# A change to a kernel

A Trainium2 kernel in raw Bass. Each change is traced through the code before it is run; then its result is given, and at the end why.

## The inputs

From the reference program:

~~~python
D_MODEL = 2048
BATCH = 1
SEQ = 256
DEPTH = 1
CHUNK = 64
EPS = 1e-6
A_HEADS = 8
A_DK = 128
A_DV = 128
A_CONV = 4
A_QK = A_HEADS * A_DK
A_V = A_HEADS * A_DV
B_HEADS = 4
B_DK = 128
B_DV = 256
B_GATE_RANK = 16
B_GATE_NORM = 16.0
B_QK = B_HEADS * B_DK
B_V = B_HEADS * B_DV
N_GROUPS = 4
EXP_PER_GROUP = 8
N_EXPERTS = N_GROUPS * EXP_PER_GROUP
TOPK_IN_GROUP = 2
D_FF_EXPERT = 512
ROW_BLOCK = 128
IN_SPLITS = (A_QK, A_QK, A_V, A_V, A_HEADS, A_HEADS,
             B_QK, B_QK, B_V, B_V, B_GATE_RANK, D_MODEL, D_MODEL)
IN_COLS = 2 * A_QK + 2 * A_V + 2 * A_HEADS + 2 * B_QK + 2 * B_V + B_GATE_RANK + 2 * D_MODEL
kernel_name = "hybrid_gdn_gla_hiermoe_block"
_drawn_inputs = setup_inputs
def setup_inputs(seed: int = 0) -> dict:
    key = jax.random.key(seed)
    ks = jax.random.split(key, 24)
    L, D = DEPTH, D_MODEL
    nrm = jax.random.normal
    dt = jnp.exp(jax.random.uniform(ks[4], (L, A_HEADS)) * (jnp.log(0.1) - jnp.log(0.001)) + jnp.log(0.001))
    return {
        "x": nrm(ks[0], (BATCH, SEQ, D), jnp.float32),
        "norm_mix": 1.0 + 0.01 * nrm(ks[1], (L, D)),
        "w_in": nrm(ks[2], (L, D, IN_COLS)) * D ** -0.5,
        "conv_a": nrm(ks[3], (L, A_CONV, 2 * A_QK + A_V)) * A_CONV ** -0.5,
        "a_log": jnp.log(jax.random.uniform(ks[5], (L, A_HEADS), minval=1.0, maxval=16.0)),
        "dt_bias": dt + jnp.log(-jnp.expm1(-dt)),
        "a_norm": 1.0 + 0.01 * nrm(ks[6], (L, A_DV)),
        "w_gk2": nrm(ks[7], (L, B_GATE_RANK, B_QK)) * B_GATE_RANK ** -0.5,
        "b_gk": 0.1 * nrm(ks[8], (L, B_QK)),
        "b_norm": 1.0 + 0.01 * nrm(ks[9], (L, B_DV)),
        "w_oa": nrm(ks[10], (L, A_V, D)) * A_V ** -0.5,
        "w_ob": nrm(ks[11], (L, B_V, D)) * B_V ** -0.5,
        "w_out": nrm(ks[12], (L, D, D)) * D ** -0.5,
        "norm_ffn": 1.0 + 0.01 * nrm(ks[13], (L, D)),
        "w_rg": nrm(ks[14], (L, D, N_GROUPS)) * D ** -0.5,
        "b_rg": 0.01 * nrm(ks[15], (L, N_GROUPS)),
        "w_re": nrm(ks[16], (L, D, N_GROUPS, EXP_PER_GROUP)) * D ** -0.5,
        "b_re": 0.01 * nrm(ks[17], (L, N_GROUPS, EXP_PER_GROUP)),
        "w1": nrm(ks[18], (L, N_EXPERTS, D, D_FF_EXPERT)) * D ** -0.5,
        "w3": nrm(ks[19], (L, N_EXPERTS, D, D_FF_EXPERT)) * D ** -0.5,
        "w2": nrm(ks[20], (L, N_EXPERTS, D_FF_EXPERT, D)) * D_FF_EXPERT ** -0.5,
        "norm_final": 1.0 + 0.01 * nrm(ks[21], (D,)),
    }
def setup_inputs(seed=0):
    import zlib
    import numpy as np
    out = dict(_drawn_inputs(seed))
    spreads = {}
    factors = {'norm_mix': 3.005,
     'a_norm': 8.0,
     'b_norm': 4.419,
     'norm_ffn': 3.853,
     'b_rg': 64.0,
     'b_re': 39.336,
     'norm_final': 30.522}
    for name, (base, spread) in spreads.items():
        noise = np.random.default_rng([zlib.crc32(name.encode()), seed]).standard_normal(out[name].shape)
        drawn = base * np.exp(spread * noise) if base else spread * noise
        out[name] = __import__('jax').numpy.asarray(drawn.astype(out[name].dtype))
    for name, factor in factors.items():
        out[name] = (out[name] * factor).astype(out[name].dtype)
    return out
~~~

## The kernel

This version passes the check below. Parts that the changes do not touch are left out, as marked.

~~~python
from contextlib import ExitStack
import concourse.bass as bass
from concourse import mybir
F32 = mybir.dt.float32
F32R = mybir.dt.float32r
I32 = mybir.dt.int32
ALU = mybir.AluOpType
ACT = mybir.ActivationFunctionType
AX = mybir.AxisListType
P = 128
D = 2048
SEQ = 256
NM = SEQ // P
KT = D // P
CB = 512
NC = D // CB
HT = KT // 2
# ... lines 18 to 24 stand in the diff
B_HEADS, B_DK, B_DV, RANK = 4, 128, 256, 16
GATE_NORM = 16.0
GH = 4
NG = A_HEADS // GH
GU = GH * NM
QSCALE = float(A_D) ** -0.5
# ... lines 31 to 44 left out
NE = GROUPS * EPG
FF = 512
FT = FF // P
CAP = 64
PAIRS = NE // 2
# ... lines 50 to 52 left out
BLOCKS = ([("gla", i, C_BQ + CB * i) for i in range(6)]
          + [("gdn0", i, c) for i, c in enumerate((C_AQ, C_AK, C_AV, C_AZ))]
          + [("gdn1", i, c + CB) for i, c in enumerate((C_AQ, C_AK, C_AV))]
          + [("gateB", i, C_MB + CB * i) for i in range(PRE)]
          + [("gdn1", 3, C_AZ + CB)]
          + [("gateA", i, C_MA + CB * i) for i in range(NC)])
RING_A = 3
NSPLIT = 2
RING_M = 16
MS = CT * CB
# ... lines 63 to 68 stand in the diff
             + [f"{w}{b}" for b in LEVELS[1:-1] for w in ("Y", "dU", "dT")]
             + ["Y64", "dU64", "wT", "u0", "S", "v1", "oi", "o", "oaT"])
STEPS = GLA_STEPS + [f"{s}.{g}" for g in range(NG) for s in GDN_STEPS]
FIRST_BLOCKS = 2
SPAN_BLOCKS = [7, 4 + PRE, 1 + NC]
# ... lines 74 to 96 left out
def build(nc, x, norm_mix, w_in, conv_a, a_log, dt_bias, a_norm, w_gk2, b_gk, b_norm, w_oa, w_ob, w_out,
          norm_ffn, w_rg, b_rg, w_re, b_re, w1, w3, w2, norm_final, y):
    x_v = x[0].rearrange("(m p) d -> p m d", p=P)
    y_v = y[0].rearrange("(m p) d -> p m d", p=P)
    win_v = w_in[0].rearrange("(p k) n -> p k n", k=KT)
    wout_v = w_out[0].rearrange("(k p) n -> p k n", p=P)
    woa_v = w_oa[0].rearrange("(k p) n -> p k n", p=P)
    wob_v = w_ob[0].rearrange("(k p) n -> p k n", p=P)
# ... lines 105 to 111 stand in the diff
            if name not in semaphores:
                semaphores[name] = ctx.enter_context(nc.semaphore(name))
            return semaphores[name]
        FREE = 53200
        ARENA = nc.sbuf_base + (-nc.sbuf_base) % 32
        arena = ctx.enter_context(nc.sbuf_tensor("arena", [P, FREE], F32))
        rounds_i = ctx.enter_context(nc.sbuf_tensor("rounds_i", [P, 2], I32))
        def cut(at, size):
            return arena[:, at:at + size], at + size
        def split_tensor(name, at, size):
            t = nc.alloc_sbuf_tensor_at(name, [P, size], F32R, offset=ARENA + 4 * at)
            return t[:, :]
# ... lines 124 to 127 left out
        OAB = H1 + KT * SEQ
        oaT_f, at = cut(OAB, A_HEADS * SEQ)
        obT_f, at = cut(at, A_HEADS * SEQ)
# ... lines 131 to 135 left out
        ringA, at = cut(RA, RING_A * CHUNK)
# ... lines 137 to 145 left out
        ringM = [arena[:, a:a + MS] for a in slot_at]
        consts = at
        x1 = arena[:, OAB:OAB + NM * D].rearrange("p (m d) -> p m d", m=NM)
        at = consts
        ident, at = cut(at, P)
        upT, at = cut(at, P)
        ones, at = cut(at, P)
        iota, at = cut(at, CAP)
# ... lines 154 to 157 left out
        wsm, at = cut(at, KT * (GROUPS + NE))
        cw, at = cut(at, 3 * A_HEADS * TAPS)
        zs, at = cut(at, NM * NSM)
        nmix, at = cut(at, KT)
        nffn, at = cut(at, KT)
        anorm, at = cut(at, 1)
        bnorm, at = cut(at, 2)
        bgk, at = cut(at, B_HEADS)
        alog, at = cut(at, A_HEADS)
        dtb, at = cut(at, A_HEADS)
        half16 = NM * A_HEADS
        beta, at = cut(at, half16)
        gdec, at = cut(at, half16)
        xa, at = cut(at, half16)
        na, at = cut(at, half16)
        gcol, at = cut(at, half16)
        gdif, at = cut(at, half16)
        eg, at = cut(at, half16)
        ekd, at = cut(at, half16)
        bhalf, at = cut(at, half16)
        beg, at = cut(at, half16)
        ss1, at = cut(at, NM)
        rstd, at = cut(at, NM)
        rstdh, at = cut(at, NM)
        ssqk, at = cut(at, 16)
        rqk, at = cut(at, 16)
        rms, at = cut(at, 16)
        rmf, at = cut(at, 16)
        pw, at = cut(at, 16)
        ss2, at = cut(at, NM)
        rstd2, at = cut(at, NM)
        nfft, at = cut(at, KT)
        ssp, at = cut(at, NM * NC)
        brg, at = cut(at, GROUPS)
        bre, at = cut(at, NE)
# ... lines 193 to 196 left out
        at = RM
        Z1_AT = at
        Z1, at = cut(at, 6 * NM * CB)
# ... lines 200 to 221 left out
        def zsl(which, i):
# ... lines 223 to 226 left out
            base = {"gla": Z1, "gdn0": Z0, "gdn1": Z1}[which]
            return base[:, i * NM * CB:(i + 1) * NM * CB].rearrange("p (m n) -> p m n", m=NM)
        at = RM + EARLY_SLOTS * MS
        x1c = []
        for i in range(2):
            t, at = cut(at, CT * SEQ)
            x1c.append(t.rearrange("p (k t) -> p k t", k=CT))
        sqs, at = cut(at, CB)
        assert at <= RA, (at, RA)
        h2, _ = cut(H1, NM * D)
        h2 = h2.rearrange("p (m k c) -> p m k c", m=NM, k=KT)
        at = SPLIT0
        xeT = []
# ... lines 240 to 252 stand in the diff
        Mt, at = cut(at, NM * NE)
        assert at <= consts, (at, consts)
# ... lines 255 to 271 stand in the diff
        tb = arena[:, MRG:MRG + NM * CB].rearrange("p (m n) -> p m n", m=NM)
        tyb = arena[:, MRG + 1024:MRG + 2048].rearrange("p (m n) -> p m n", m=NM)
        psum = ctx.enter_context(nc.psum_tensor("psum", [P, 8 * CB], F32))
        def bank(i, n=CB):
            return psum[:, i * CB:i * CB + n]
        def pair(step):
            return psum[:, (4 + 2 * (STEPS.index(step) % 2)) * CB:(4 + 2 * (STEPS.index(step) % 2)) * CB + 2 * CB]
        def drained(step):
            base, _, g = step.partition(".")
            g = int(g or 0)
            if base[0] == "Y" and base != "Y1":
# ... lines 283 to 296 left out
        def wait(eng, what):
            eng.wait_ge(sem(what[0]), what[1])
# ... lines 299 to 313 left out
        class Splitter:
# ... lines 315 to 329 left out
            def before(self, step, most=CHUNKS):
                i = STEPS.index(step)
                end, last = chunks_before(i), chunks_before(i - 1) if i else 0
# ... lines 333 to 339 left out
        def _(sp):
            sp.dma_start(xs0[:, 0, :], x_v[:, 0, :]).then_inc(sem("x_in0"), 16)
            sp.dma_start(nmix, norm_mix[0].rearrange("(p k) -> p k", k=KT)).then_inc(sem("nmix_in"), 16)
            sp.dma_start(xs0[:, 1, :], x_v[:, 1, :]).then_inc(sem("x_in1"), 16)
            def load(x, src):
                if x >= RING_A:
                    sp.wait_ge(sem("w_lo"), x - RING_A + 1)
# ... lines 347 to 362 left out
            for c in range(NC):
                if c == 1:
                    wait(sp, ("o_lo", 2))
                    for m in range(NM):
                        sp.dma_start(x1[:, m, :], x_v[:, m, :]).then_inc(sem("x_back"), 16)
# ... lines 368 to 371 left out
            def load_pair(pair, n, u, lo, hi, first=False):
                for j in range(lo, hi):
                    part, e = divmod(j, 2)
                    v, q = ((w1_v, w3_v, w2_v)[part // 4], part % 4)
                    slot = (PER_PAIR * u + j) % RING_M
                    if not first:
                        sp.wait_ge(sem("slotM_free"), n * PER_PAIR + (PER_PAIR * u + j + 1))
                    sp.dma_start(ringM[slot], v[bass.ds(pair * 2 + e, 1), :, q * MS:(q + 1) * MS]
                                 .rearrange("a p n -> (a p) n")).then_inc(sem(f"slotM{slot // 2}"), 16)
            wait(sp, ("mT", NC))
            load_pair(0, 0, 0, 0, EARLY_SLOTS, first=True)
            wait(sp, ("w_lo", CHUNKS))
            load_pair(0, 0, 0, EARLY_SLOTS, EARLY_SLOTS + RING_A, first=True)
            wait(sp, ("chunk", CHUNKS))
            load_pair(0, 0, 0, EARLY_SLOTS + RING_A, RING_M - 1, first=True)
            wait(sp, ("ss2", 1))
            wait(sp, ("logits", NC))
            load_pair(0, 0, 0, RING_M - 1, RING_M, first=True)
            wait(sp, ("rounds_ready", 1))
# ... lines 391 to 419 stand in the diff
            def link(ins):
                links[0] += 1
                ins.then_inc(sem("pool_link"), 1)
                pool.wait_ge(sem("pool_link"), links[0])
            nc.gpsimd.memset(ident, 0.0)
            nc.gpsimd.memset(ones, 1.0)
            nc.gpsimd.memset(pw, -0.5)
            link(nc.gpsimd.memset(upT, 1.0))
            nc.gpsimd.affine_select(out=ident, in_=ident, compare_op=ALU.not_equal, fill=1.0, base=0,
                                    pattern=[[-1, P]], channel_multiplier=1).then_inc(sem("ident"), 1)
            link(nc.gpsimd.affine_select(out=upT, in_=upT, compare_op=ALU.is_ge, fill=0.0, base=0,
                                         pattern=[[1, P]], channel_multiplier=-1))
            def small(dst, src, name):
                pool.dma_start(dst, src, allow_slow_non_contiguous=True).then_inc(sem(name), 16)
# ... lines 434 to 446 left out
            def masks(upper):
# ... lines 448 to 450 left out
                for part in range(2):
                    for b in LEVELS:
                        mb = P // (2 * b)
                        if upper:
                            base, st = ((-1000, [[-2 * b, mb], [1000, 2], [0, b]]) if part == 0
                                        else (b - 1, [[2 * b, mb], [0, 2], [0, b]]))
                        else:
                            base, st = ((-b, [[-2 * b, mb], [-1000, 2], [0, b]]) if part == 0
# ... lines 459 to 474 left out
            nc.gpsimd.tensor_tensor(rmf[:, 0:8], rms[:, 0:8], pw[:, 0:8], ALU.pow).then_inc(sem("b_rf"), 1)
            wait(pool, ("attn", len(LEVELS)))
            masks(upper=False)
            for g in range(NG):
# ... lines 479 to 501 left out
                nc.gpsimd.tensor_tensor(rqk, ssqk, pw, ALU.pow).then_inc(sem("rqk"), 1)
# ... lines 503 to 536 left out
            wait(pool, ("ss2", 1))
            link(nc.gpsimd.tensor_scalar(ss2, ss2, 1.0 / D, EPS, ALU.mult, ALU.add))
            nc.gpsimd.tensor_tensor(rstd2, ss2, pw[:, 0:NM], ALU.pow).then_inc(sem("rstd2"), 1)
            wait(pool, ("rounds_ready", 1))
            rounds = pool.value_load(rounds_i[0:1, 0:1], min_val=1, max_val=SEQ // CAP)
# ... lines 542 to 544 left out
            with pool.Fori(0, rounds) as r:
                with pool.Fori(0, PAIRS) as p:
                    n = r * PAIRS + p
                    pool.wait_ge(sem("gath"), n * 4 + 4)
                    pool.wait_ge(sem("combT"), n + 1)
                    for m in range(NM):
                        i = nc.gpsimd.tensor_tensor(
                            s4[:, m], io, pos[:, bass.ds(m * NE + 2 * p, 2)].unsqueeze(2).to_broadcast([P, 2, CAP]),
                            ALU.subtract)
                    pool.drain()
                    nc.gpsimd.tensor_scalar(sel, sel, 0.0, None, ALU.is_equal).then_inc(sem("sel"), 1)
                    pool.wait_ge(sem("sel"), n + 1)
                    for m in range(NM):
                        i = nc.gpsimd.tensor_tensor(
                            g4[:, m], s4[:, m],
                            Wt[:, bass.ds(m * NE + 2 * p, 2)].unsqueeze(2).to_broadcast([P, 2, CAP]), ALU.mult)
                    i.then_inc(sem("selg"), 1)
# ... lines 562 to 578 stand in the diff
                act.wait_ge(sem(f"raw{x % RING_A}"), 16 * (x // RING_A + 1))
                if x >= NSPLIT:
                    act.wait_ge(sem("chunk"), x - NSPLIT + 1)
                nc.scalar.activation(w_hi[x % NSPLIT], ringA[:, x % RING_A, :], ACT.Copy).then_inc(sem("w_hi"), 1)
            def evac(b):
# ... lines 584 to 592 left out
                for m in range(NM):
                    if which in ("gateA", "gateB"):
                        j = nc.scalar.activation(dst[:, m, :], bank(2 * (b % 2) + m), ACT.Tanh,
                                                 scale=rstdh[:, m:m + 1])
                    else:
                        j = nc.scalar.activation(dst[:, m, :], bank(2 * (b % 2) + m), ACT.Copy,
                                                 scale=rstd[:, m:m + 1])
# ... lines 600 to 603 left out
            for m in range(NM):
                act.wait_ge(sem(f"x_in{m}"), 16)
                nc.scalar.activation(Z1[:, m * D:(m + 1) * D], xs0[:, m, :], ACT.Square,
                                     accum_out=ss1[:, m:m + 1]).then_inc(sem("ss1"), 1)
            sp_ = Splitter(high, evac)
            act.wait_ge(sem("nmix_in"), 16)
            for i in range(8):
                act.wait_ge(sem("xTp"), i + 1)
                for k in range(2):
                    j = nc.scalar.activation(hTh[:, 2 * i + k, :], bank(i)[:, k * SEQ:(k + 1) * SEQ], ACT.Copy,
                                             scale=nmix[:, 2 * i + k:2 * i + k + 1])
# ... lines 615 to 627 left out
            nc.scalar.activation(mh(beta), zs3[:, :, 0:A_HEADS], ACT.Tanh, scale=0.5).then_inc(sem("tbeta"), 1)
# ... lines 629 to 648 left out
            nc.scalar.activation(T_["bqT"], pair("bqT"), ACT.Copy, scale=QSCALE).then_inc(sem("bqT"), 1)
            for i, b in enumerate(LEVELS):
# ... lines 651 to 655 left out
                nc.scalar.activation(T_["bE"], T_["bE"], ACT.Exp, scale=1.0 / GATE_NORM).then_inc(sem("bE"), 1)
# ... lines 657 to 660 left out
            nc.scalar.activation(T_["bE"], T_["bE"], ACT.Exp, scale=1.0 / GATE_NORM).then_inc(sem("bE"), 1)
            result("kd")
            nc.scalar.activation(T_["kdtok"], pair("kd")[:, 0:512], ACT.Copy).then_inc(sem("kdtok"), 1)
            result("bS")
            nc.scalar.activation(T_["bS"], pair("bS"), ACT.Copy).then_inc(sem("bS"), 1)
            bg = Z1[:, 4 * 1024:6 * 1024]
            nc.scalar.activation(T_["bth"], bg, ACT.Tanh, scale=0.5).then_inc(sem("bth"), 1)
# ... lines 668 to 674 left out
            nc.scalar.activation(T_["bkT"], T_["bo"][:, 1024:2048], ACT.Square).then_inc(sem("b_sq"), 1)
            for g in range(NG):
# ... lines 677 to 683 left out
                for i, w in ((0, "zqT"), (2, "zvT")):
                    result(w + s)
                    nc.scalar.activation(zg[i][:, :, TAPS - 1:], pair(w + s).rearrange("p (h t) -> p h t", h=GH),
                                         ACT.Copy).then_inc(sem(w), 1)
# ... lines 688 to 690 left out
                for i in range(3):
                    for h in range(GH):
                        j = nc.scalar.activation(c[i].rearrange("p (h t) -> p h t", h=GH)[:, h, :],
                                                 zg[i][:, h, 0:SEQ], ACT.Copy,
                                                 scale=cwv[:, i, g * GH + h, 0:1])
                    j.then_inc(sem("tap0"), 1)
                for i in range(3):
                    sp_.before("ssq" + s, most=2 if i else 3)
                    act.wait_ge(sem("conv"), 3 * g + i + 1)
                    nc.scalar.activation(T_[f"zT{i}"][:, 0:1024], c[i], ACT.Tanh, scale=0.5).then_inc(sem("tconv"), 1)
                wait(act, ("Dn", g + 1))
                nc.scalar.activation(T_["Dm"], T_["Dm"], ACT.Exp, scale=-1.0).then_inc(sem("expD"), 1)
                wait(act, ("DTn", g + 1))
                nc.scalar.activation(T_["DT"], T_["DT"], ACT.Exp).then_inc(sem("expDT"), 1)
                for i in range(2):
                    act.wait_ge(sem("silu"), 3 * g + i + 1)
                    nc.scalar.activation(T_[f"zT{i}"][:, 0:1024], c[i], ACT.Square).then_inc(sem("sq"), 1)
                result("khT" + s)
                nc.scalar.activation(T_["zT1"][:, 0:1024], pair("khT" + s), ACT.Copy).then_inc(sem("khT"), 1)
                for i, b in enumerate(LEVELS[1:]):
                    result(f"Y{b}" + s)
                    nc.scalar.activation(T_["Y"], pair(f"Y{b}" + s), ACT.Copy).then_inc(sem("Y"), 1)
# ... lines 713 to 718 left out
                nc.scalar.activation(T_["T"][:, 0:512], pair("u0" + s)[:, 0:512], ACT.Copy).then_inc(sem("u0"), 1)
                result("S" + s)
                nc.scalar.activation(T_["aS"], pair("S" + s)[:, 0:512], ACT.Copy).then_inc(sem("a_S"), 1)
                result("v1" + s)
                nc.scalar.activation(T_["T"][:, 512:1024], pair("v1" + s)[:, 0:512], ACT.Copy).then_inc(sem("v1"), 1)
                nc.scalar.activation(T_["L1"], Zb[:, 3 * 1024:4 * 1024], ACT.Tanh, scale=0.5).then_inc(sem("tz"), 1)
                sp_.before("o" + s)
                wait(act, ("a_o", g + 1))
                nc.scalar.activation(T_["zT1"][:, 0:1024], T_["Y"], ACT.Square).then_inc(sem("a_sq"), 1)
# ... lines 728 to 730 left out
            for i, o in enumerate((oaT_f, obT_f)):
                nc.scalar.activation(o_hi[i], o, ACT.Copy).then_inc(sem("o_hi"), 1)
            def high_columns(j):
                c = MERGE[j][0]
                act.wait_ge(sem("mTp"), j + 1)
                nc.scalar.activation(hTh[:, CT * c:CT * (c + 1), :].rearrange("p k t -> p (k t)"),
                                     psum[:, 6 * CB:8 * CB], ACT.Copy, scale=0.5).then_inc(sem("mTh"), 1)
# ... lines 738 to 751 left out
            for c in range(NC):
                sp_.follow(min(CH_MERGE + BCH * (c + 1) + 1, CHUNKS))
                act.wait_ge(sem("x1"), 2 * (c + 1))
                for m in range(NM):
                    if c or m:
                        act.wait_ge(sem("sq2"), NM * c + m)
                    nc.scalar.activation(sqs, x1[:, m, c * CB:(c + 1) * CB], ACT.Square,
                                         accum_out=ssp[:, m * NC + c:m * NC + c + 1]).then_inc(sem("sq2"), 1)
# ... lines 760 to 762 left out
            wait(act, ("rstd2", 1))
            for m in range(NM):
                nc.scalar.activation(h2[:, m], x1[:, m, :].rearrange("p (c k) -> p k c", k=KT), ACT.Copy,
                                     scale=rstd2[:, m:m + 1]).then_inc(sem("h2"), 1)
            wait(act, ("r_d", 1))
            nc.scalar.activation(rt["ed"], rt["d"], ACT.Exp).then_inc(sem("r_exp"), 1)
            wait(act, ("r_dm", 1))
            nc.scalar.activation(rt["e2"], rt["dm"], ACT.Exp).then_inc(sem("r_exp"), 1)
            wait(act, ("rounds_ready", 1))
# ... lines 772 to 827 stand in the diff
            def link(ins):
                links[0] += 1
                ins.then_inc(sem("dve_link"), 1)
                dve.wait_ge(sem("dve_link"), links[0])
            tt = nc.vector.tensor_tensor
            ts = nc.vector.tensor_scalar
            stt = nc.vector.scalar_tensor_tensor
            def low(x):
                dve.wait_ge(sem("w_hi"), x + 1)
                tt(w_lo[x % NSPLIT], ringA[:, x % RING_A, :], w_hi[x % NSPLIT].bitcast(F32), ALU.subtract)\
# ... lines 838 to 856 left out
            stt(na, xa, -1.0, xa, ALU.mult, ALU.min).then_inc(sem("na"), 1)
# ... lines 858 to 867 left out
            tt(gdif, pair("gc")[:, half16:2 * half16], gcol, ALU.subtract).then_inc(sem("gcol"), 1)
# ... lines 869 to 873 left out
            tt(b4, pair("gkT").rearrange("p (h t) -> p h t", h=B_HEADS),
               bgk.unsqueeze(2).to_broadcast([P, B_HEADS, SEQ]), ALU.add).then_inc(sem("gkx"), 1)
            dve.wait_ge(sem("gkx"), 1)
            stt(T_["bE"], T_["bT"], -1.0, T_["bT"], ALU.mult, ALU.min).then_inc(sem("gkn"), 1)
# ... lines 878 to 893 left out
            def add_level(i):
# ... lines 895 to 899 left out
                tt(T_["attn"], T_["attn"], T_["btmp"], ALU.add).then_inc(sem("attn"), 1)
                dve.wait_ge(sem("attn"), i + 1)
            for i, b in enumerate(LEVELS):
# ... lines 903 to 911 left out
                tt(eup, bup, ref, ALU.subtract).then_inc(sem("bdist"), 1)
# ... lines 913 to 942 left out
            ts(rms[:, 0:8], rms[:, 0:8], 1.0 / B_DV, EPS, ALU.mult, ALU.add).then_inc(sem("b_ms"), 1)
# ... lines 944 to 952 left out
            for i in range(2):
                result(f"obT{i}")
                for hf in range(2):
                    src = pair(f"obT{i}").rearrange("p (h f t) -> p h f t", h=2, f=2)[:, :, hf, :]
# ... lines 957 to 959 left out
            for g in range(NG):
# ... lines 961 to 983 left out
                for w in range(3):
                    dve.wait_ge(sem("tap0"), 3 * g + w + 1)
                    c4 = c[w].rearrange("p (h t) -> p h t", h=GH)
                    for k in range(1, TAPS):
                        if k < 3:
                            sp_.before("ssq" + s, most=1)
                        for h in range(GH):
                            wk = cwv[:, w, g * GH + h, k:k + 1]
                            src = zg[w][:, h, k:k + SEQ]
# ... lines 993 to 1016 left out
                stt(units(T_["U"]), units(pair("Y1" + s)), -1.0, idb, ALU.mult, ALU.add).then_inc(sem("U"), 1)
                stt(units(T_["T"]), units(T_["gB"]), -1.0, idb, ALU.mult, ALU.add).then_inc(sem("T"), 1)
                for i, b in enumerate(LEVELS[1:]):
# ... lines 1020 to 1023 left out
                    tt(T_["U"], T_["U"], pair(f"dU{b}" + s), ALU.subtract).then_inc(sem("U"), 1)
                    if b != 64:
                        dve.wait_ge(sem("T"), 6 * g + i + 1)
                        tt(T_["T"], T_["T"], pair(f"dT{b}" + s), ALU.subtract).then_inc(sem("T"), 1)
                    sp_.rest()
                result("oi" + s)
                tt(units(T_["inter"], GH), units(pair("oi" + s)[:, 0:512], GH),
                   mh(eg)[:, 1, hs_g].unsqueeze(2).to_broadcast([P, GH, P]), ALU.mult).then_inc(sem("inter"), 1)
# ... lines 1032 to 1039 left out
                nc.vector.reduce_sum(rms[:, 0:8], units(T_["zT1"][:, 0:1024]), axis=AX.X).then_inc(sem("a_ms"), 1)
# ... lines 1041 to 1051 left out
            for i, o in enumerate((oaT_f, obT_f)):
                dve.wait_ge(sem("o_hi"), i + 1)
                tt(o_lo[i], o, o_hi[i].bitcast(F32), ALU.subtract).then_inc(sem("o_lo"), 1)
            def low_columns(j):
                c = MERGE[j][0]
                dve.wait_ge(sem("mTh"), j + 1)
                stt(hTl[:, CT * c:CT * (c + 1), :].rearrange("p k t -> p (k t)"), psum[:, 6 * CB:8 * CB], 0.5,
                    hTh[:, CT * c:CT * (c + 1), :].rearrange("p k t -> p (k t)").bitcast(F32), ALU.mult,
                    ALU.subtract).then_inc(sem("mT"), 1)
            for j, (c, a_at, b_at, end) in enumerate(MERGE):
# ... lines 1062 to 1070 left out
                dve.wait_ge(sem("chunk"), end)
# ... lines 1072 to 1081 left out
                tt(gateA[:, :, cs], gateA[:, :, cs], tyb, ALU.add).then_inc(sem("merged"), 1)
# ... lines 1083 to 1087 left out
            for c in range(NC):
# ... lines 1089 to 1091 left out
                for m in range(NM):
                    if c == 0 and m == 0:
                        dve.wait_ge(sem("x_back"), 16 * NM)
                    tt(x1[:, m, cs], bank(2 * (c % 2) + m), x1[:, m, cs], ALU.add).then_inc(sem("x1"), 1)
            dve.wait_ge(sem("sq2"), NM * NC)
            nc.vector.reduce_sum(ss2, ssp.rearrange("p (m c) -> p m c", m=NM), axis=AX.X).then_inc(sem("ss2"), 1)
            dve.wait_ge(sem("small_in"), SMALL)
            dve.wait_ge(sem("logits"), NC)
# ... lines 1100 to 1111 left out
            wait(dve, ("rstd2", 1))
# ... lines 1113 to 1117 left out
            tt(m_(rt["d"]), m_(rt["lg"]), spread(rt["gm"], GROUPS), ALU.subtract).then_inc(sem("r_d"), 1)
# ... lines 1119 to 1133 left out
            tt(rt["dm"], rt["m2"], rt["m1"], ALU.subtract).then_inc(sem("r_dm"), 1)
# ... lines 1135 to 1151 left out
            tt(mge(Wt), m_(rt["ws"]).unsqueeze(2).to_broadcast([P, NM, GROUPS, EPG]), fg4, ALU.mult)
# ... lines 1153 to 1155 left out
            link(ts(pos, pos, 1.0, None, ALU.subtract))
            link(nc.vector.reduce_max(rt["mx"], bank(2, NE), axis=AX.X))
            ts(rt["c1"], rt["mx"], float(CAP), None, ALU.is_gt)
            ts(rt["c2"], rt["mx"], float(2 * CAP), None, ALU.is_gt)
            link(ts(rt["c3"], rt["mx"], float(3 * CAP), 1.0, ALU.is_gt, ALU.add))
            link(tt(rt["c1"], rt["c1"], rt["c2"], ALU.add))
# ... lines 1162 to 1168 stand in the diff
                    dve.wait_ge(sem("gath"), n * 4 + (b + 5))
                    tt(xeT[u][:, 4 * b:4 * b + 4, :], bank(2 + b % 2).rearrange("p (k s) -> p k s", k=4),
                       nffn[:, 4 * b:4 * b + 4].unsqueeze(2).to_broadcast([P, 4, P]), ALU.mult)\
                        .then_inc(sem("xe"), 1)
            def expert_pair(n, u, more):
                dve.wait_ge(sem("hth"), n + 1)
                stt(hid, hid, 1.0, bank(0), ALU.add, ALU.mult).then_inc(sem("hs"), 1)
                dve.wait_ge(sem("hs"), n + 1)
                dve.wait_ge(sem("slotM_free"), n * PER_PAIR + 2 * RING_M)
# ... lines 1178 to 1208 stand in the diff
            def done(step, ins):
                ins.then_inc(sem(full(step)[0]), 1)
            def open_pair(step):
                i = STEPS.index(step)
                if i >= 2:
                    wait(pe, drained(STEPS[i - 2]))
            def chunk(x, m_banks, lhs, k0, start, stop):
                pe.wait_ge(sem("w_lo"), x + 1)
                wh, wl = w_hi[x % NSPLIT], w_lo[x % NSPLIT]
                for m in range(NM):
                    for k in range(CT):
                        cs, ms = slice(k * CB, (k + 1) * CB), slice(m * P, (m + 1) * P)
# ... lines 1221 to 1233 left out
            pe.wait_ge(sem("ident"), 1)
# ... lines 1235 to 1342 left out
            for j in range(2):
                st = f"obT{j}"
                open_pair(st)
                for h in range(2):
                    for f in range(2):
                        for n in range(NM):
                            src = T_["bo"][:, n * 1024 + (2 * j + h) * B_DV + f * P:][:, 0:P]
# ... lines 1350 to 1471 left out
            def transpose_x1(c):
                pe.wait_ge(sem("x1"), 2 * (c + 1))
                if c:
                    wait(pe, ("x1T", c))
                else:
                    wait(pe, ("gyb", NC))
# ... lines 1478 to 1490 left out
            for c in range(NC):
                if c >= 2:
                    pe.wait_ge(sem("x1"), 2 * (c - 1))
                elif c == 1:
                    pe.wait_ge(sem("gya"), NC)
                else:
                    pe.wait_ge(sem("tb"), NC - PRE)
# ... lines 1498 to 1517 left out
            mm(bank(2, NE), ones, Mt[:, NE:2 * NE], start=False, stop=True).then_inc(sem("ranks"), 1)
            wait(pe, ("rounds_ready", 1))
            wait(pe, ("h2", 2))
            pe.sem_inc(sem("slotM_free"), RING_M)
            pe.sem_inc(sem("gath"), 4)
            pe.sem_inc(sem("combT"), 1)
            pe.sem_inc(sem("xadd"), 8)
            more_rounds = pe.value_load(rounds_i[0:1, 1:2], min_val=0, max_val=SEQ // CAP - 1)
            def gather(n, b, first=False):
                if not first or b >= 2:
                    pe.wait_ge(sem("xe"), n * 4 + (b - 1))
                for k in range(4):
                    for m in range(NM):
                        i = mm(bank(2 + b % 2)[:, k * P:(k + 1) * P], h2[:, m, 4 * b + k, :],
                               sel[:, m * P:(m + 1) * P], start=(m == 0), stop=(m == NM - 1))
                i.then_inc(sem("gath"), 1)
# ... lines 1534 to 1566 stand in the diff
                    pe.wait_ge(sem(f"slotM{at % RING_M // 2}"), it * 96 + 32 * (at // RING_M + 1))
                    return [ringM[at % RING_M + e] for e in range(2)]
                pe.wait_ge(sem("xe"), n * 4 + 4)
                for w in range(2):
                    if w:
                        pe.wait_ge(sem("comb"), n + 1)
                    for q in range(4):
                        src = arrived(8 * w + 2 * q)
# ... lines 1575 to 1579 left out
                        i.then_inc(sem("slotM_free"), 2)
                if more:
                    pe.wait_ge(sem("sel"), n + 2)
                    gather(n + 1, 0)
                pe.wait_ge(sem("hid"), n + 1)
                for t in range(FT):
                    i = tr(bank(0)[:, t * P:(t + 1) * P], hid[:, t::FT], ident)
                i.then_inc(sem("actT"), 1)
                if more:
                    weights_in(n + 1)
# ... lines 1590 to 1597 stand in the diff
                        for e in range(2):
                            i = mm(bank(4 + k)[e * CAP:(e + 1) * CAP, :],
                                   aT[:, t * P + e * CAP:t * P + (e + 1) * CAP], src[e][:, k * CB:(k + 1) * CB],
                                   start=(t == 0), stop=(t == FT - 1))
# ... lines 1602 to 1618 stand in the diff
            weights_in(0)
            with pe.Fori(0, more_rounds * (PAIRS // UNROLL) + (PAIRS // UNROLL - 1)) as i:
                for u in range(UNROLL):
                    expert_pair(i * UNROLL + u, i, u, True)
            end = more_rounds * (PAIRS // UNROLL) + (PAIRS // UNROLL - 1)
            expert_pair(more_rounds * PAIRS + (PAIRS - 2), end, 0, True)
            expert_pair(more_rounds * PAIRS + (PAIRS - 1), end, 1, False)
_INS = ["x", "norm_mix", "w_in", "conv_a", "a_log", "dt_bias", "a_norm", "w_gk2", "b_gk", "b_norm", "w_oa", "w_ob",
        "w_out", "norm_ffn", "w_rg", "b_rg", "w_re", "b_re", "w1", "w3", "w2", "norm_final"]
def kernel(**inputs):
# ... lines 1629 to 1634 left out
    for name in _INS:
        a = _np.ascontiguousarray(inputs[name])
        arrays[f"in_{name}"] = a
        args.append(nc.dram_tensor(f"in_{name}", a.shape, _mybir.dt.from_np(a.dtype), kind="ExternalInput").ap())
    args.append(nc.dram_tensor("out_y", (1, SEQ, D), _mybir.dt.float32, kind="ExternalOutput").ap())
# ... lines 1640 to 1642 left out
~~~

## The check

Each version is built for the chip and then run in the instruction-level simulator with its race detector on. The run must end, and the outputs must be finite and agree with the reference within bounds. A version can fail by a data race, a semaphore race, a deadlock, NaN or inf, wrong values, a read of memory that it has not written, or a refusal by the build. The simulator fills memory that was never written with NaN and refuses most reads of bytes that still belong to an earlier tile. The race detector takes semaphore waits and drains, with what follows from them, as order. Queue order serves between TensorE's matmuls and transposes, except in the row-tile case below; on another engine it does not order a compute instruction's write after an earlier compute instruction's read, whatever the distance. It also counts as data races, when nothing orders them, two engines on one PSUM bank and 32-partition quadrant, reads included; two matmuls from different row tiles of one tiling mode into one bank and quadrant; and two Pool instructions in which different Q7 cores both read or both write the same 16 partitions, the cores being counted from each operand's start partition. A wait on an engine's compute instruction covers its earlier compute instructions. Most reads of SBUF or PSUM bytes last written under another tensor's name are refused, padding included.

## Change 1, to the kernel above

~~~diff
--- before.py
+++ after.py
@@ -18,7 +18,6 @@
 SLOT = HT * CB
 CT = 4
 CHUNK = CT * CB
-HALF = D // 2
 BCH = KT // CT
 EPS = 1e-6
 A_HEADS, A_D, TAPS = 8, 128, 4
@@ -63,6 +62,7 @@
 PER_PAIR = 24
 UNROLL = 2
 EARLY_SLOTS = 10
+COMB_BANK = [4, 4, 6, 4]
 GLA_STEPS = (["small", "cw", "smallT", "blrT", "gc", "gkT", "bqT", "bkT", "lv_eye"]
              + [f"lv{b}" for b in LEVELS] + ["kd", "bS", "bo0", "bo1", "obT0", "obT1"])
 GDN_STEPS = (["zqT", "zkT", "zvT", "gcb", "ssq", "ktok", "vtok", "khT", "A", "PT", "Y1"]
@@ -105,7 +105,6 @@
     w1_v = w1[0].rearrange("e (p k) f -> e p (k f)", k=KT)
     w3_v = w3[0].rearrange("e (p k) f -> e p (k f)", k=KT)
     w2_v = w2[0].rearrange("e (p t) n -> e p (t n)", t=FT)
-    w2_h = w2[0].rearrange("e (p t) n -> e p t n", t=FT)
     with ExitStack() as ctx:
         semaphores = {}
         def sem(name):
@@ -240,13 +239,17 @@
         for i in range(2):
             t, at = cut(at, KT * P)
             xeT.append(t.rearrange("p (k s) -> p k s", k=KT))
-        Ysb, at = cut(at, D)
+        y_hi, y_lo = [], []
+        for i in range(2):
+            y_hi.append(split_tensor(f"y_hi{i}", at, CB))
+            y_lo.append(split_tensor(f"y_lo{i}", at + CB, CB))
+            at += 2 * CB
         aT, at = cut(at, FT * P)
         hid, at = cut(at, FF)
         comb = []
         for i in range(2):
-            t, at = cut(at, SEQ)
-            comb.append(t)
+            comb.append(split_tensor(f"comb{i}", at, SEQ))
+            at += SEQ
         sel, at = cut(at, NM * P)
         pos, at = cut(at, NM * NE)
         Wt, at = cut(at, NM * NE)
@@ -255,17 +258,15 @@
         selg, at = cut(RM + (EARLY_SLOTS + 1) * MS, NM * P)
         assert at <= RA, (at, RA)
         nfin, junk = ringM[0], arena[:, slot_at[1]:slot_at[3]]
-        xn = ringM[3].rearrange("p (m n) -> p m n", m=NM)
         at = MASKS
         rt = {}
         for n, s in [("lg", 8), ("le", 64), ("gm", 2), ("d", 8), ("ed", 8), ("den", 2), ("pt", 2), ("eq", 16),
                      ("cum", 16), ("fg", 8), ("pr", 64), ("ls", 16), ("m1", 2), ("d1", 16), ("f1", 16), ("ls2", 16),
                      ("m2", 2), ("d2", 16), ("f2", 16), ("dm", 2), ("e2", 2), ("s2", 2), ("r2", 2), ("w1", 2),
                      ("w2", 2), ("fs", 16), ("ws", 16), ("wa", 16), ("mx", 1), ("c1", 1), ("c2", 1), ("c3", 1),
-                     ("rf", 1), ("ssq4", NM * (NC + 1))]:
+                     ("rf", 1), ("gate", 2)]:
             rt[n], at = cut(at, s)
         assert at <= MASKS + len(LEVELS) * P, at
-        ssq4 = rt["ssq4"].rearrange("p (m c) -> p m c", m=NM)
         o_hi = [split_tensor(f"o{b}_hi", TEMPS + 4096 * i, 2048) for i, b in enumerate("ab")]
         o_lo = [split_tensor(f"o{b}_lo", TEMPS + 4096 * i + 2048, 2048) for i, b in enumerate("ab")]
         MRG = TEMPS + 8192
@@ -391,29 +392,16 @@
             rounds = sp.value_load(rounds_i[0:1, 0:1], min_val=1, max_val=SEQ // CAP)
             load_pair(0, 0, 0, RING_M, PER_PAIR)
             load_pair(1, 0, 1, 0, PER_PAIR)
-            more_rounds = sp.value_load(rounds_i[0:1, 1:2], min_val=0, max_val=SEQ // CAP - 1)
-            end = more_rounds * (PAIRS // UNROLL) + (PAIRS // UNROLL - 1)
-            with sp.Fori(1, end) as i:
+            with sp.Fori(1, rounds * (PAIRS // UNROLL)) as i:
                 with sp.Fori(i & (PAIRS // UNROLL - 1), (i & (PAIRS // UNROLL - 1)) + 1) as p:
                     for u in range(UNROLL):
                         load_pair(p * UNROLL + u, i * UNROLL, u, 0, PER_PAIR)
-            load_pair(PAIRS - 2, more_rounds * PAIRS + (PAIRS - 2), 0, 0, PER_PAIR)
-            load_pair(PAIRS - 1, more_rounds * PAIRS + (PAIRS - 2), 1, 0, 2 * RING_M - PER_PAIR + 8)
-            for j in range(16, PER_PAIR):
-                piece, e = divmod(j - 16, 2)
-                slot = (PER_PAIR + j) % RING_M
-                sp.wait_ge(sem("slotM_free"), more_rounds * (PAIRS * PER_PAIR) + ((PAIRS - 1) * PER_PAIR + j + 1))
-                sp.dma_start(ringM[slot].rearrange("p (t n) -> p t n", t=2),
-                             w2_h[2 * (PAIRS - 1) + e, :, 2 * (piece % 2):2 * (piece % 2) + 2,
-                                  (piece // 2) * HALF:(piece // 2 + 1) * HALF]).then_inc(sem(f"slotM{slot // 2}"), 16)
-            sp.wait_ge(sem("slotM_free"), more_rounds * (PAIRS * PER_PAIR) + (PAIRS * PER_PAIR + RING_M - 8))
+            sp.wait_ge(sem("slotM_free"), rounds * (PER_PAIR * PAIRS) + (2 * RING_M - PER_PAIR))
             sp.dma_start(nfin, norm_final.partition_broadcast(P)).then_inc(sem("nfin_in"), 16)
             for m in range(NM):
-                for h, name in enumerate(("y_lo", "y_hi")):
-                    wait(sp, (name, m + 1))
-                    sp.dma_start(y_v[:, m, h * HALF:(h + 1) * HALF], x1[:, m, h * HALF:(h + 1) * HALF])\
-                        .then_inc(sem("y_out"), 16)
-            sp.wait_ge(sem("y_out"), 32 * NM)
+                wait(sp, ("y_ready", m + 1))
+                sp.dma_start(y_v[:, m, :], x1[:, m, :]).then_inc(sem("y_out"), 16)
+            sp.wait_ge(sem("y_out"), 16 * NM)
         @block.gpsimd
         def _(pool):
             links = [0]
@@ -562,17 +550,9 @@
                 pool.drain()
                 nc.gpsimd.tensor_scalar(pos, pos, float(-CAP), None, ALU.add)
                 pool.drain()
-            more_rounds = pool.value_load(rounds_i[0:1, 1:2], min_val=0, max_val=SEQ // CAP - 1)
-            more_rounds = pool.value_load(rounds_i[0:1, 1:2], min_val=0, max_val=SEQ // CAP - 1)
-            pool.wait_ge(sem("nfin_in"), 16)
-            for m in range(NM):
-                pool.wait_ge(sem("xadd"), more_rounds * (8 * PAIRS) + (8 * PAIRS + m + 1))
-                nc.gpsimd.tensor_tensor(xn[:, m, 0:CB], x1[:, m, 0:CB], nfin[:, 0:CB], ALU.mult)\
-                    .then_inc(sem("xn_pool"), 1)
-            for m in range(NM):
-                pool.wait_ge(sem("ss4"), m + 1)
-                nc.gpsimd.tensor_tensor(rstd2[:, m:m + 1], ss2[:, m:m + 1], pw[:, 0:1], ALU.pow)\
-                    .then_inc(sem("rstd3"), 1)
+            wait(pool, ("ss4", 1))
+            link(nc.gpsimd.tensor_scalar(ss2, ss2, 1.0 / D, EPS, ALU.mult, ALU.add))
+            nc.gpsimd.tensor_tensor(rstd2, ss2, pw[:, 0:NM], ALU.pow).then_inc(sem("rstd3"), 1)
         @block.scalar
         def _(act):
             def high(x):
@@ -772,56 +752,37 @@
             more_rounds = act.value_load(rounds_i[0:1, 1:2], min_val=0, max_val=SEQ // CAP - 1)
             def weights_out(n, u):
                 act.wait_ge(sem("combT"), n + 2)
-                nc.scalar.activation(comb[u], bank(1, SEQ), ACT.Copy).then_inc(sem("comb"), 1)
-            def gate_and_transpose(n):
+                nc.scalar.activation(comb[u], bank(1, SEQ), ACT.Copy)
+                nc.scalar.activation(rt["gate"][:, u:u + 1], bank(1)[:, SEQ:SEQ + 1], ACT.Copy)\
+                    .then_inc(sem("comb"), 1)
+            def expert_pair(n, u, more):
                 act.wait_ge(sem("slotM_free"), n * PER_PAIR + RING_M + 8)
                 nc.scalar.activation(hid, bank(0), ACT.Tanh, scale=0.5).then_inc(sem("hth"), 1)
                 act.wait_ge(sem("actT"), n + 1)
                 nc.scalar.activation(aT, bank(0), ACT.Copy).then_inc(sem("aT"), 1)
-            def expert_pair(n, u):
-                gate_and_transpose(n)
-                weights_out(n + 1, 1 - u)
+                if more:
+                    weights_out(n + 1, 1 - u)
                 for k in range(NC):
                     if k < NC - 1:
                         act.wait_ge(sem("down"), n * (NC - 1) + k + 1)
                     else:
                         act.wait_ge(sem("slotM_free"), n * PER_PAIR + (RING_M + PER_PAIR))
-                    nc.scalar.activation(Ysb[:, k * CB:(k + 1) * CB], bank(4 + k), ACT.Copy).then_inc(sem("yev"), 1)
+                    if k >= 2:
+                        act.wait_ge(sem("cmb"), n * 8 + 2 * k - 2)
+                    nc.scalar.activation(y_hi[k % 2], bank(4 + k), ACT.Copy, scale=rt["gate"][:, u:u + 1])\
+                        .then_inc(sem("yev"), 1)
             weights_out(0, 0)
             with act.Fori(0, more_rounds * (PAIRS // UNROLL) + (PAIRS // UNROLL - 1)) as i:
                 for u in range(UNROLL):
-                    expert_pair(i * UNROLL + u, u)
-            expert_pair(more_rounds * PAIRS + (PAIRS - 2), 0)
-            last = more_rounds * PAIRS + (PAIRS - 1)
-            gate_and_transpose(last)
-            def squares(k, m):
-                act.wait_ge(sem("xadd"), last * 8 + (8 + 2 * k + m + 1))
-                nc.scalar.activation(junk[:, (2 * k + m) * CB:(2 * k + m + 1) * CB], x1[:, m, k * CB:(k + 1) * CB],
-                                     ACT.Square, scale=float(D) ** -0.5,
-                                     accum_out=ssq4[:, m, k:k + 1]).then_inc(sem("ss3"), 1)
-            def evict(k):
-                if k % 2 == 0:
-                    act.wait_ge(sem("down"), last * (NC - 1) + k // 2 + 1)
-                else:
-                    act.wait_ge(sem("slotM_free"), last * PER_PAIR + (RING_M + 16 + 4 * (k // 2 + 1)))
-                nc.scalar.activation(Ysb[:, k * CB:(k + 1) * CB], bank(4 + k), ACT.Copy).then_inc(sem("yev"), 1)
-            evict(0)
-            evict(1)
-            squares(0, 0)
-            squares(0, 1)
-            evict(2)
-            squares(1, 0)
-            evict(3)
-            squares(1, 1)
-            for k in range(2, NC):
+                    expert_pair(i * UNROLL + u, u, True)
+            expert_pair(more_rounds * PAIRS + (PAIRS - 2), 0, True)
+            expert_pair(more_rounds * PAIRS + (PAIRS - 1), 1, False)
+            for k in range(NC):
                 for m in range(NM):
-                    squares(k, m)
-            act.wait_ge(sem("xn_pool"), NM)
-            act.wait_ge(sem("xn_dve"), NM)
-            for m in range(NM):
-                act.wait_ge(sem("rstd3"), m + 1)
-                nc.scalar.activation(x1[:, m, 0:HALF], xn[:, m], ACT.Copy, scale=rstd2[:, m:m + 1])\
-                    .then_inc(sem("y_lo"), 1)
+                    act.wait_ge(sem("xadd"), more_rounds * (8 * PAIRS) + (8 * PAIRS + 2 * k + m + 1))
+                    nc.scalar.activation(junk[:, (2 * k + m) * CB:(2 * k + m + 1) * CB], x1[:, m, k * CB:(k + 1) * CB],
+                                         ACT.Square, accum_out=ssp[:, m * NC + k:m * NC + k + 1])\
+                        .then_inc(sem("ss3"), 1)
         @block.vector
         def _(dve):
             links = [0]
@@ -1162,7 +1123,6 @@
             stt(rounds_i[:, 1:2], rt["c3"], -1.0, rt["c1"], ALU.add, ALU.add)
             tt(rounds_i[:, 0:1], rt["c1"], rt["c3"], ALU.add).then_inc(sem("rounds_ready"), 1)
             dve.wait_ge(sem("rounds_ready"), 1)
-            nc.vector.memset(ssq4[:, :, NC:NC + 1], EPS)
             more_rounds = dve.value_load(rounds_i[0:1, 1:2], min_val=0, max_val=SEQ // CAP - 1)
             def gathered(n, u):
                 for b in range(4):
@@ -1178,31 +1138,31 @@
                 tt(hid, hid, bank(1), ALU.mult).then_inc(sem("hid"), 1)
                 if more:
                     gathered(n + 1, 1 - u)
-                base = 4 if more else 0
+                def low_part(k):
+                    dve.wait_ge(sem("yev"), n * NC + k + 1)
+                    stt(y_lo[k % 2], bank(4 + k), rt["gate"][:, u:u + 1], y_hi[k % 2].bitcast(F32), ALU.mult,
+                        ALU.subtract).then_inc(sem("ylo"), 1)
+                low_part(0)
+                low_part(1)
                 for k in range(NC):
-                    if k == 2 and not more:
-                        dve.wait_ge(sem("nfin_in"), 16)
-                        for m in range(NM):
-                            dve.wait_ge(sem("xadd"), n * 8 + (8 + NM + m + 1))
-                            tt(xn[:, m, CB:HALF], x1[:, m, CB:HALF], nfin[:, CB:HALF], ALU.mult)\
-                                .then_inc(sem("xn_dve"), 1)
                     for m in range(NM):
                         dve.wait_ge(sem("cmb"), n * 8 + (2 * k + m + 1))
-                        tt(x1[:, m, k * CB:(k + 1) * CB], x1[:, m, k * CB:(k + 1) * CB],
-                           bank(base + (2 * k + m) % 4), ALU.add).then_inc(sem("xadd"), 1)
+                        tt(x1[:, m, k * CB:(k + 1) * CB], x1[:, m, k * CB:(k + 1) * CB], bank(COMB_BANK[k] + m),
+                           ALU.add).then_inc(sem("xadd"), 1)
+                    if k < 2:
+                        low_part(k + 2)
             gathered(0, 0)
             with dve.Fori(0, more_rounds * (PAIRS // UNROLL) + (PAIRS // UNROLL - 1)) as i:
                 for u in range(UNROLL):
                     expert_pair(i * UNROLL + u, u, True)
             expert_pair(more_rounds * PAIRS + (PAIRS - 2), 0, True)
             expert_pair(more_rounds * PAIRS + (PAIRS - 1), 1, False)
+            dve.wait_ge(sem("ss3"), NM * NC)
+            nc.vector.reduce_sum(ss2, ssp.rearrange("p (m c) -> p m c", m=NM), axis=AX.X).then_inc(sem("ss4"), 1)
+            dve.wait_ge(sem("nfin_in"), 16)
+            wait(dve, ("rstd3", 1))
             for m in range(NM):
-                dve.wait_ge(sem("ss3"), NM * NC - 1 + m)
-                nc.vector.reduce_sum(ss2[:, m:m + 1], ssq4[:, m], axis=AX.X).then_inc(sem("ss4"), 1)
-            for m in range(NM):
-                wait(dve, ("rstd3", m + 1))
-                stt(x1[:, m, HALF:D], x1[:, m, HALF:D], rstd2[:, m:m + 1], nfin[:, HALF:D], ALU.mult, ALU.mult)\
-                    .then_inc(sem("y_hi"), 1)
+                stt(x1[:, m, :], x1[:, m, :], rstd2[:, m:m + 1], nfin, ALU.mult, ALU.mult).then_inc(sem("y_ready"), 1)
         @block.tensor
         def _(pe):
             mm, tr = nc.tensor.matmul, nc.tensor.transpose
@@ -1534,33 +1494,11 @@
             def weights_in(n):
                 pe.wait_ge(sem("selg"), n + 1)
                 for m in range(NM):
-                    i = tr(bank(1)[:, m * P:(m + 1) * P], selg[:, m * P:(m + 1) * P], ident)
+                    tr(bank(1)[:, m * P:(m + 1) * P], sel[:, m * P:(m + 1) * P], ident)
+                for m in range(NM):
+                    i = mm(bank(1)[:, SEQ:SEQ + 1], selg[:, m * P:(m + 1) * P], ones[:, 0:1], start=(m == 0),
+                           stop=(m == NM - 1))
                 i.then_inc(sem("combT"), 1)
-            def last_down(n, u, arrived):
-                def combine(k):
-                    pe.wait_ge(sem("yev"), n * NC + (k + 1))
-                    for m in range(NM):
-                        j = 2 * k + m
-                        if j >= 4:
-                            pe.wait_ge(sem("xadd"), n * 8 + (j + 5))
-                        mm(bank(j % 4), comb[u][:, m * P:(m + 1) * P], Ysb[:, k * CB:(k + 1) * CB], start=True,
-                           stop=True).then_inc(sem("cmb"), 1)
-                for piece in range(4):
-                    src = arrived(16 + 2 * piece)
-                    half, tp = divmod(piece, 2)
-                    for k in range(2):
-                        for t in range(2):
-                            for e in range(2):
-                                i = mm(bank(4 + 2 * half + k)[e * CAP:(e + 1) * CAP, :],
-                                       aT[:, (2 * tp + t) * P + e * CAP:(2 * tp + t) * P + (e + 1) * CAP],
-                                       src[e][:, t * HALF + k * CB:t * HALF + (k + 1) * CB],
-                                       start=(tp == 0 and t == 0), stop=(tp == 1 and t == 1))
-                        if tp == 1 and k == 0:
-                            i.then_inc(sem("down"), 1)
-                    i.then_inc(sem("slotM_free"), 2)
-                    if piece:
-                        combine(piece - 1)
-                combine(NC - 1)
             def expert_pair(n, it, u, more):
                 def arrived(j):
                     at = PER_PAIR * u + j
@@ -1590,8 +1528,6 @@
                     gather(n + 1, 1)
                 pe.wait_ge(sem("aT"), n + 1)
                 pe.wait_ge(sem("xadd"), n * 8 + 8)
-                if not more:
-                    return last_down(n, u, arrived)
                 for t in range(FT):
                     src = arrived(16 + 2 * t)
                     for k in range(NC):
@@ -1602,17 +1538,19 @@
                         if t == FT - 1 and k < NC - 1:
                             i.then_inc(sem("down"), 1)
                     i.then_inc(sem("slotM_free"), 2)
-                for b in range(2, 4):
-                    gather(n + 1, b)
                 for k in range(NC):
+                    if more and k % 2 == 0:
+                        gather(n + 1, 2 + k // 2)
+                    pe.wait_ge(sem("ylo"), n * NC + (k + 1))
                     for m in range(NM):
-                        j = 2 * k + m
-                        if j < 4:
-                            pe.wait_ge(sem("yev"), n * NC + (j + 1))
-                        else:
-                            pe.wait_ge(sem("xadd"), n * 8 + (j + 5))
-                        mm(bank(4 + j % 4), comb[u][:, m * P:(m + 1) * P], Ysb[:, k * CB:(k + 1) * CB], start=True,
-                           stop=True).then_inc(sem("cmb"), 1)
+                        if k == 1:
+                            pe.wait_ge(sem("xadd"), n * 8 + (8 + m + 1))
+                        elif k == 3:
+                            pe.wait_ge(sem("xadd"), n * 8 + (8 + 2 + m + 1))
+                        ms = slice(m * P, (m + 1) * P)
+                        mm(bank(COMB_BANK[k] + m), comb[u][:, ms], y_hi[k % 2], start=True, stop=False)
+                        mm(bank(COMB_BANK[k] + m), comb[u][:, ms], y_lo[k % 2], start=False, stop=True)\
+                            .then_inc(sem("cmb"), 1)
             pe.wait_ge(sem("sel"), 1)
             for b in range(4):
                 gather(0, b, first=True)
~~~

### Trace

1. The diff, in its order.
   - Constants: `HALF` and `w2_h` go; `COMB_BANK = [4, 4, 6, 4]` arrives.
   - SBUF: `Ysb` becomes `y_hi[2]`, `y_lo[2]` of 512 F32R words each. `comb` becomes F32R. `xn` and `ssq4` go; `rt["gate"]` arrives.
   - SP: one loop loads every pair, the split last w2 load goes, and the `slotM_free` threshold before `nfin` and the output stores change.
   - Pool: `xn` multiplies go; one `ss2`, `rstd2` computation after `ss4`.
   - ACT: `weights_out` also copies `bank(1)[:, SEQ:SEQ+1]` to `gate`; eviction writes `y_hi[k % 2]` scaled by `gate`; squares go to `ssp`.
   - DVE: `low_part` writes `y_lo` from `bank(4 + k)` and raises `ylo`; adds read `bank(COMB_BANK[k] + m)`; final norm is changed.
   - PE: `weights_in` transposes `sel` and sums `selg` into column 256 of bank 1; `last_down` goes; the combine loop uses two matmuls per output, with new waits.

2. SBUF size: `Ysb` was 2048 words; the four new pieces are 4 × 512 = 2048. `comb` stays 256 words each. `gate` takes 2 words where `ssq4` took 10. No growth.

3. `weights_in`: do `sel` and `selg` hold the right pair? `weights_in(n)` waits for `selg` ≥ n+1, and `selg` is raised after `sel` was made and read by Pool. Pool rewrites `sel` for pair n+1 only after `combT` ≥ n+2, and PE's initial `sem_inc(combT, 1)` plus pair n's increment gives n+2 exactly after the last matmul of `weights_in(n)`. The preceding transposes are earlier TensorE instructions, so the wait covers them. Column 256 lies inside bank 1 (512 columns). Its `start` clears accumulation bits, not the transposed data. This is sound.

4. `gate` on ACT: the copy raises `comb`, and the eviction's scale reads it later. PE waits `comb` ≥ n+1 before the second weight half, then goes on to `down`, on which ACT waits. A semaphore chain therefore lies between write and read. DVE's `low_part` waits for `yev`, which comes after. Pair n+2's rewrite of `gate[u]` needs `combT` n+3, which PE raises after `hid` of pair n+1; DVE issued that after the low parts of pair n and waits in between cover them.

5. SP threshold: after N pairs, PE has raised `slotM_free` to 16 + 24(N−1) + 16 = 24N + 8 once w1 and w3 of the last pair are read. The wait is 384·rounds + 8 with N = 16·rounds, the same value. In the last pair, u = 1 and j = 8..15 land in (24+j) % 16 = 0..7, so slots 0, 1 and 2 are free then; w2 (j = 16..23) uses slots 8..15. `nfin` and `junk` are safe.

6. Buffer reuse of `y_hi`: at k = 2 ACT waits `cmb` ≥ 8n+2, after both outputs of k = 0 and hence the matmuls reading `y_hi[0]`; DVE's `low_part(0)` had to precede them through `ylo`. At k = 3 the wait is 8n+4, which does the same for `y_hi[1]`. For `y_lo[0]`, DVE has waited `cmb` 8n+2 before `low_part(2)`. These close.

7. PSUM banks of the combine, pair n = 0. The down projection leaves k = 0..3 in banks 4, 5, 6, 7. ACT reads bank 4 (`yev` 1), then bank 5 (`yev` 2). DVE runs `low_part(0)` on bank 4 after `yev` ≥ 1, giving `ylo` 1, then `low_part(1)` on bank 5 after `yev` ≥ 2, giving `ylo` 2. On PE at k = 0:
   `pe.wait_ge(sem("ylo"), n * NC + (k + 1))` waits for `ylo` ≥ 1 only. Then m = 0 writes `bank(4 + 0)`, whose ACT and DVE reads are complete. m = 1 writes `bank(4 + 1)`, bank 5, with no further wait, because the inner waits stand only under `k == 1` and `k == 3`.

8. Does anything else order bank 5's readers before that write? `ylo` 1 implies `yev` 1 only, so neither ACT's read of bank 5 nor `low_part(1)` is implied. With `more`, `gather(n + 1, 2)` precedes and waits for `xe` ≥ 4(n+1)+1; DVE raises `xe` in `gathered`, before `low_part(0)`, so it says nothing of bank 5. The earlier `xadd` ≥ 8n+8 belongs to the previous pair. The removed code had PE wait `yev` ≥ j+1 for each bank 4+j; that per-bank wait went with the block. Nothing orders the matmul into bank 5 after the ACT read or after the DVE read of it.
   The overlap is also plausible in time: `low_part(1)` follows `low_part(0)` at once on DVE, while PE needs only the two `m = 0` matmuls before writing bank 5. All 128 partitions are involved, so it is also a same-bank collision, which the Trainium skill's PSUM page says the hardware neither arbitrates nor stalls. `start=True` would additionally replace the data `low_part(1)` needs.

9. The other trips. k = 1 waits `ylo` ≥ 2 and `xadd` 8n+8+m+1, so banks 4 and 5 were drained by the adds of k = 0: ordered. k = 2 waits `ylo` ≥ 3 and writes banks 6 and 7, while `low_part(3)` on bank 7 raises `ylo` 4 and ACT's read raises `yev` 4: the same gap again. k = 3 waits `ylo` ≥ 4 and `xadd` 8n+10+m+1, so banks 4 and 5 of k = 1 are drained.

10. Deadlock check: k = 0 needs `ylo` 1, the adds need `cmb` 1 and 2, `low_part(2)` needs `yev` 3, which needs `cmb` 2. Each lies earlier in the chain, so no cycle shows. Operand checks: `low_part` has one PSUM tensor, one SBUF tensor and an SBUF pointer scalar, legal on VectorE; `comb`, `y_hi` and `y_lo` are all F32R for the matmuls.

11. Weighing: bank 5 at k = 0 and bank 7 at k = 2 are unordered on every pair, whatever the schedule, and the first pair reaches them before any output exists. Corrupted values could follow, but the race detector would meet the unordered access first. The forecast is a data race on PSUM bank 5 between the k = 0, m = 1 combine matmul and the reads of that bank by DVE and ACT.

Verdict before the run: it fails with a data race (chance of passing: 4 in 100).

### Result

The version deadlocked.

~~~text
DeadlockException: Deadlock detected!
simulate(): machine quiescent with 15 timeline(s) still parked — deadlock:
  Core 0: DVE waits for PE, PE waits for DVE.
  The program has branches, so an instruction said to be still to come may never run.
  Core 0: DVE is stuck at I-2763 (TensorTensor, kernel.py:1130): gath (Sem159) is 11 and must be >= 12. PE I-7334 (Matmult, kernel.py:1491) adds 1 on each pass of its loop, and PE is stuck in that loop at I-7412; 11 more instructions would add to it.
  Core 0: PE is stuck at I-7412 (Matmult, kernel.py:1551): ylo (Sem251) is 0 and must be >= 1. DVE I-2769 (TensorScalarPtr, kernel.py:1143) would add 1, but comes 2 instructions after I-2763, where DVE is stuck; 15 more instructions would add to it.
  Core 0: SP is stuck at I-391 (DMACopy, kernel.py:380): slotM_free (Sem122) is 40 and must be >= 41. PE I-7252
~~~

## Trying a fix

DVE needs `gath` 12 and sees 11; PE needs `ylo` 1 and sees 0. Four counts from the start, four gathers of pair 0, and `b` = 0, 1, 2 of pair 1 make 11. The twelfth is `gather(n + 1, 3)`, which `if more and k % 2 == 0` puts at `k` = 2, behind the `ylo` wait of `k` = 0. DVE finishes all of `gathered(n + 1, 1 - u)` before `low_part(0)`. SP, in the cut line, waits for `slotM_free` 41 behind PE. A repair must issue both gathers before the first `ylo` wait, where the removed loop had them. Behind it lies the gap of steps 7 to 9: banks 5 and 7 are written before their low parts, so each bank pair needs `ylo` 2 or 4.

~~~diff
--- before.py
+++ after.py
@@ -1539,8 +1539,9 @@
                             i.then_inc(sem("down"), 1)
                     i.then_inc(sem("slotM_free"), 2)
+                if more:
+                    for b in range(2, 4):
+                        gather(n + 1, b)
                 for k in range(NC):
-                    if more and k % 2 == 0:
-                        gather(n + 1, 2 + k // 2)
-                    pe.wait_ge(sem("ylo"), n * NC + (k + 1))
+                    pe.wait_ge(sem("ylo"), n * NC + (2 * (k // 2) + 2))
                     for m in range(NM):
                         if k == 1:
~~~

Both gathers wait only for `xe` from `b` = 0 and 1, so DVE reaches its low parts. `ylo` 2 covers banks 4 and 5, `ylo` 4 covers 6 and 7. The stricter wait at `k` = 2 could close a cycle, but `low_part(3)` needs only `yev` 4, which needs `cmb` 8n+4 from `k` = 1, and the adds of `k` = 1. The remaining risk is a fault in the gate column of bank 1 or in left-out lines; a pass is likely. Chance of passing: 88 in 100.

The patched version passed the check.

The pass confirms that the moved gathers and the stricter `ylo` wait together end the deadlock. It does not prove the stricter `ylo` wait, which no run tested alone, and the patched version was not run on a chip. The patch cures the fault. It gives up gather b = 3 between the trips k = 1 and k = 2, and the k = 0 output to bank 4 now waits for bank 5 too. The try said that a repair must issue both gathers before the first `ylo` wait, which is too strict: DVE could instead take its b = 3 step after the adds of k = 0, since PE issues gather b = 3 once k = 1 is done and before the `ylo` wait of k = 2. That form too needs the `ylo` wait mended.

## Why change 1 failed

The deciding rule is that each queue runs in order, as the message shows in placing the `ylo` increment after the instruction where DVE is stuck. A wait cannot be met by work queued behind a wait that depends on it. Before the change, PE's gathers ahead of the combine protected DVE's order. A chip would hang on the same unmet waits: the Trainium skill's hang page names unsatisfiable semaphore waits as a cause.

The trace in hindsight. Step 10 is wrong: "Each lies earlier in the chain, so no cycle shows." It followed `ylo`, `cmb` and `yev` but left out `gath`. Step 8 had written that DVE raises `xe` in `gathered`, before `low_part(0)`, yet never asked which PE trip issues gather b = 3.

Step 1 is loose on SP: the loop loads every pair except the first two, which stand before it, and the `slotM_free` threshold changes only in form. Both forms equal 384·rounds + 8, because `more_rounds` is `rounds` less one.

Step 4 miscounts once: `weights_out(n + 2, u)` waits for `combT` ≥ n+4, not n+3, and `weights_in(n + 2)` raises that value after `hid` of pair n+1. Its conclusion about `gate` stands.

Step 7 has DVE running the low parts in pair 0; it never reaches them. Step 11's race "on every pair, whatever the schedule" is therefore never met: PE parks at the k = 0 wait, before the write to bank 5. Its claims that the first pair reaches those banks and that the race detector would meet the unordered access first are false for the same reason.

The gap in steps 7 to 9 is nevertheless visible in the code, though no run showed it. The patched version does not have it: `n * NC + (2 * (k // 2) + 2)` asks for 2 at k = 0 and 1, and for 4 at k = 2 and 3, above the pair's base.

To carry over. When a change moves a producer's step into a later loop trip, as with gather b = 3 here, list for the consumer's queue every wait ahead of the increment that the earlier trip needs, and count the semaphore at that point.
